# A change to a kernel

A Trainium2 kernel in raw Bass. Each change is traced through the code before it is run; then its result is given, and at the end why.

## The inputs

From the reference program:

~~~python
D_MODEL = 1024
BATCH = 1
SEQ = 512
DEPTH = 1
HEAD_DIM = 64
BRANCH_W = D_MODEL // 4
N_BRANCH = 4
N_HEADS = BRANCH_W // HEAD_DIM
SC_K = 3
SB_BLOCK = 128
SSM_GROUPS = 2
SSM_STATE = 64
SSM_CONV_K = 4
SSM_CHUNK = 256
SSM_CONV_DIM = BRANCH_W + 2 * SSM_GROUPS * SSM_STATE
MOBA_BLOCK = 256
MOBA_TOPK = 3
MOBA_QCHUNK = 128
SEQ_MULTIPLE = 256
FFN_HIDDEN = ((8 * D_MODEL + 3 * 256 - 1) // (3 * 256)) * 256
RMS_EPS = 1e-6
W_A_IN = 3 * BRANCH_W
W_B_IN = 3 * BRANCH_W
W_C_IN = BRANCH_W + SSM_CONV_DIM + N_HEADS
W_D_IN = 3 * BRANCH_W
W_G_IN = N_BRANCH * D_MODEL
IN_SPLITS = [W_A_IN, W_A_IN + W_B_IN, W_A_IN + W_B_IN + W_C_IN,
             W_A_IN + W_B_IN + W_C_IN + W_D_IN]
N_IN = W_A_IN + W_B_IN + W_C_IN + W_D_IN + W_G_IN
CHUNK = 64
EPS = 1e-6
ATT_HEADS = 16
ATT_KV_HEADS = 2
ATT_GROUP = ATT_HEADS // ATT_KV_HEADS
ATT_WIDTH = ATT_HEADS * HEAD_DIM
KV_WIDTH = ATT_KV_HEADS * HEAD_DIM
WINDOW = 128
WINDOW_CHUNKS = WINDOW // CHUNK
ROPE_THETA = 500000.0
def setup_inputs(seed=0):
    out = dict(first_inputs(seed))
    for name, value in second_inputs(seed + 1).items():
        if name != "x":
            out[name + "_2"] = value
    return out
def setup_inputs(seed=0):
    import zlib
    import numpy as np
    out = dict(_drawn_inputs(seed))
    spreads = {}
    factors = {'ssm_conv_b': 4.486,
     'ssm_norm_g': 6.155,
     'norm2_g': 4.616,
     'final_g': 2.75,
     'norm_g_2': 3.039,
     'b_merge_2': 24.563,
     'att_sinks_2': 64.0,
     'sg_b_2': 2.889,
     'sg_ln_g_2': 8.0,
     'sg_ln_b_2': 28.96}
    for name, (base, spread) in spreads.items():
        noise = np.random.default_rng([zlib.crc32(name.encode()), seed]).standard_normal(out[name].shape)
        drawn = base * np.exp(spread * noise) if base else spread * noise
        out[name] = __import__('jax').numpy.asarray(drawn.astype(out[name].dtype))
    for name, factor in factors.items():
        out[name] = (out[name] * factor).astype(out[name].dtype)
    return out
~~~

## The kernel

This version passes the check below. Parts that the changes do not touch are left out, as marked.

~~~python
import numpy as np
import concourse.bass as bass
from concourse import mybir
from contextlib import ExitStack
from dataclasses import dataclass
SEQ, DM = 512, 1024
P = 128
KD = DM // P
TT = SEQ // P
HEADS, DH = 4, 64
BW = HEADS * DH
FFN = 2816
# ... lines 13 to 17 left out
HALF = SEQ // 2
# ... lines 19 to 55 left out
def build_program(nc, x, par, cst1, cst2a, w_in, w_branch, w_o, w_gu, w_down, w_in2, sg_w, sg_b, ln_g,
# ... lines 57 to 62 left out
    with ctx:
# ... lines 64 to 67 left out
        def sem(name):
            if name not in sems:
                sems[name] = ctx.enter_context(nc.semaphore(name))
            return sems[name]
# ... lines 72 to 77 left out
        xT = place("xT", [P, KD, SEQ], 60)
        hh = place("hh", [P, KD, SEQ], 76, f32r)
        hl = place("hl", [P, KD, SEQ], 92, f32r)
# ... lines 81 to 171 left out
        y2h, y2l = hh, hl
# ... lines 173 to 177 left out
        u_hi = place("u_hi", [P, 3, 4, HALF], 48, f32r)
# ... lines 179 to 185 left out
        wa = [place(f"wa{f}", [P, 4, 512], Z0 + 32 + 8 * f) for f in range(2)]
        w_sum = place("w_sum", [P, 4, 512], Z0 + 92)
# ... lines 188 to 190 left out
        o_lo = [place(f"o_lo{i}", [P, 4, HALF], Z0 + at, f32r) for i, at in enumerate((80, 100, 64))]
        w_hi = [place(f"w_hi{i}", [P, 4, 512], Z0 + 16 * i, f32r) for i in range(2)]
        w_lo = [place(f"w_lo{i}", [P, 4, 512], Z0 + 16 * i + 8, f32r) for i in range(2)]
        xr = [place(f"xr{t}", [P, DM], Z0 + at) for t, at in enumerate((84, 88, 72, 76))]
# ... lines 195 to 199 left out
        ident = c1[:, 0:128]
# ... lines 201 to 259 left out
        def head_rows(h):
            return slice(64 * (h % 2), 64 * (h % 2) + 64)
# ... lines 262 to 284 left out
        n_o2 = n_gs + 8
        N_UNITS = n_o2
# ... lines 287 to 289 left out
        T_END = tiles_before(N_UNITS)
        SEVEN = []
# ... lines 292 to 352 left out
        def free_before(T):
            return T - 3
        def wide(t, s):
            return t[:, s].rearrange("p (k a) c -> p k (a c)", a=2)
        wb = [wide(raw, (n_o2 + 1 - f) % 2) for f in range(2)]
# ... lines 358 to 364 stand in the diff
        N_SEVEN = len(SEVEN)
        C_END = SEVEN[-1].c0 + sums_of(SEVEN[-1].kind)
        p1_s, p5_s, u2_s, v_s = (lambda t: y2[:, t, :]), (lambda t: y2[:, 2 + t, :]), (lambda t: y2[:, 4 + t, :]), (lambda t: y2[:, 6 + t, :])
        def kept(m):
            return slice(0, HALF if m < 4 else SEQ)
        K_GROUPS = (slice(0, 2), slice(2, 3), slice(3, 4))
        def later(ks):
            return slice(4 + ks.start, 4 + ks.stop)
        def raw_count(n):
            def dmas(m):
                return 2 if N_VV <= m < N_VV + 2 or n_b0 <= m < n_c0 or n_d0 <= m <= n_e0 else 1
            return 16 * sum(dmas(m) for m in range(n % 2, n + 1, 2))
        block = ctx.enter_context(nc.Block())
        @block.sync
        def _(sp):
# ... lines 380 to 382 left out
            def load(n, src, dst=None):
                sp.dma_start(raw[:, n % 2] if dst is None else dst, src).then_inc(sem(f"raw_in{n % 2}"), 16)
            def slot_free(n):
                if n >= 2:
                    sp.wait_ge(sem("lo_done"), 2 * (n - 1))
# ... lines 388 to 417 left out
            def stream(n0, count, sources):
                with sp.Fori(0, count // 2) as i:
                    for j in range(2):
# ... lines 421 to 424 left out
                        sp.wait_ge(sem("lo_done"), 2 * u + 2 * (n0 - 1))
                        for src, dst in parts:
                            sp.dma_start(dst, src).then_inc(sem(f"raw_in{slot}"), 16)
# ... lines 428 to 443 left out
                        sp.wait_ge(sem("tile_free"), tiles_before(8))
# ... lines 445 to 447 left out
                        sp.wait_ge(sem("tile_free"), tiles_before(12))
# ... lines 449 to 467 left out
                sp.wait_ge(sem("tile_free"), tiles_before(n0 + part))
# ... lines 469 to 475 left out
            def stream_pairs(n0, first, second):
                with sp.Fori(0, 4) as p:
                    for j, (w, c0) in enumerate((first, second)):
# ... lines 479 to 481 left out
                        sp.wait_ge(sem("lo_done"), 4 * p + 2 * (n0 + j - 1))
                        sp.dma_start(raw[:, slot], src).then_inc(sem(f"raw_in{slot}"), 16)
            def swap_rotary(p):
                sp.wait_ge(sem("tile_free"), tiles_before(n_qz + 2 * p) + 2)
# ... lines 486 to 514 left out
            for f in range(2):
                sp.dma_start(wa[f][:, :, :], cols(w_o2, f * 512, 512, 0, 4)).then_inc(sem("wT_in"), 16)
            stream(n_gs + 4, 4, both(tiles_of(w_so, 0)))
            for i, f in enumerate((1, 0)):
                slot_free(n_o2 + i)
                load(n_o2 + i, cols(w_o2, f * 512, 512, 4, 4), wb[f])
            sp.wait_ge(sem("y2_sum"), KD)
            sp.dma_start(fg2b[:, :], fg2_row.partition_broadcast(P)).then_inc(sem("c2_in"), 16)
            for t, h, done, count in ((2, 0, "out_dve", 1), (2, 1, "out_act", 1), (3, 0, "out_dve", 2), (3, 1, "out_act", 2),
                                      (0, 1, "out_dve", 3), (0, 0, "out_dve", 4), (1, 0, "out_act", 3), (1, 1, "out_dve", 5)):
                sp.wait_ge(sem(done), count)
                sp.dma_start(out[t * P:(t + 1) * P, h * 512:(h + 1) * 512], xr[t][:, h * 512:(h + 1) * 512]).then_inc(sem("o_out"), 16)
            sp.wait_ge(sem("o_out"), 128)
        @block.gpsimd
        def _(pool):
            def rest(n, s, with_b=False):
                pool.wait_ge(sem("hi_done"), n + 1)
# ... lines 532 to 534 left out
                for j in range(2):
# ... lines 536 to 538 left out
                    last.then_inc(sem("lo_done"), 1)
# ... lines 540 to 546 left out
            for j in range(2):
                if j == 1:
                    pool.wait_ge(sem("hi_done"), 1)
# ... lines 550 to 554 left out
                last.then_inc(sem("lo_done"), 1)
# ... lines 556 to 561 left out
            def first_rests(u):
                pool.wait_ge(sem("s_hi"), 5 * u.w + 1)
                plain_rest(u, A11, 0, 0)
                plain_rest(u, A12, 0, 1).then_inc(sem("lo_done"), 1)
            def fourth_rest(u):
                pool.wait_ge(sem("hi_done"), u.n + 1)
                pool.wait_ge(sem("s_made"), 3 * u.w + 3)
                plain_rest(u, A22, 1, 1).then_inc(sem("lo_done"), 1)
            def third_sum(u):
                pool.wait_ge(sem(f"raw_in{u.n % 2}"), raw_count(u.n))
                if u.w:
                    pool.wait_ge(sem("s3_lo"), u.w)
                nc.gpsimd.tensor_tensor(third_of(u), raw_block(u, 0, 0), raw_block(u, 1, 0), sub).then_inc(sem("s3_made"), 1)
# ... lines 575 to 581 left out
            def seven_group(units, after):
# ... lines 583 to 589 left out
                for u, nx in zip(units, units[1:] + [None]):
                    third_rest(u)
                    if nx:
                        if u.i:
                            pool.wait_ge(sem("c_sum"), u.c0)
# ... lines 595 to 605 left out
                rests(n0 + part + 1, HIDDEN[f + 1][0].n if f < len(FFN_PARTS) - 1 else n_e0)
            def no_product(u):
                return
            rests(n_e0, n_ga)
            pool.wait_ge(sem("t_made"), 5)
            seven_group(SECOND, no_product)
# ... lines 612 to 618 stand in the diff
                    pool.wait_ge(sem("mixed_ps"), KD)
                for k in range(4):
                    last = nc.gpsimd.tensor_tensor(low[:, k, :], block[:, k, :], as_f32(high[:, k, :]), sub)
                last.then_inc(sem("lo_done" if i else "first_block_lo"), 1)
            rests(n_gs + 5, n_gs + 6)
            block_rest(L_P1, wa[0])
            rests(n_gs + 6, N_UNITS)
            pool.wait_ge(sem("s_made"), 3 * N_SEVEN + 1)
            for k in range(4):
# ... lines 628 to 646 stand in the diff
                o = xr[t][:, h * 512:(h + 1) * 512]
                nc.gpsimd.tensor_tensor(o, o, fg2b[:, h * 512:(h + 1) * 512], mult).then_inc(sem("row_pre"), 1)
        MIX = {11: [("dt",)], 12: [("dtT",)], 13: [("xsT",)], 14: [("acs",)],
               15: [("cb", 0), ("mh1", 0), ("mask", 0), ("mhm", 0)], 16: [("mh1", 1), ("mh2", 0), ("mhm", 1)],
               18: [("mh2", 1), ("mh1", 2)], 19: [("cb", 1), ("mask", 1), ("mhm", 2)],
# ... lines 652 to 666 left out
        def _(pe):
            mm = nc.tensor.matmul
            def gemm_fm(T, n, s, xh, xl, kts, col, first, whi_=whi, wlo_=wlo, hooks=None, ready=None):
# ... lines 670 to 672 left out
                    pe.wait_ge(sem("tile_free"), free_before(T) if isinstance(T, int) else Tv - 3)
                else:
                    pe.wait_ge(sem("xg_kept"), T + 1)
                if first:
                    pe.wait_ge(sem("hi_done"), n + 1)
# ... lines 678 to 685 left out
                if whi_ is whi:
                    pe.wait_ge(sem("lo_done"), 2 * n + 1 + col // P)
# ... lines 688 to 692 left out
            def wide_unit(n, half, T0, hook):
                s = n % 2
                for t in range(TT):
                    o, tok = bank_of(T0 + t)[:, :], slice(t * P, (t + 1) * P)
                    if half == 0:
                        pe.wait_ge(sem("tile_free"), free_before(T0 + t))
                    if t == 0:
                        pe.wait_ge(sem("hi_done"), n + 1)
                    for i in range(4):
                        w = whi[:, s, 2 * i:2 * i + 2, :].rearrange("p a c -> p (a c)")
                        mm(o, hh[:, 4 * half + i, tok], w, start=(half == 0 and i == 0), stop=False)
                        mm(o, hl[:, 4 * half + i, tok], w, start=False, stop=False)
                    if t == 0:
                        pe.wait_ge(sem("lo_done"), 2 * n + 2)
                    for i in range(4):
                        w = wlo[:, s, 2 * i:2 * i + 2, :].rearrange("p a c -> p (a c)")
                        last = mm(o, hh[:, 4 * half + i, tok], w, start=False, stop=(half == 1 and i == 3))
# ... lines 710 to 714 left out
            def unit_fm(n, xh=hh, xl=hl, kts=KD, after=None, hooks=None, ready=None):
# ... lines 716 to 720 left out
            def unit_last_k(n, xh, xl, kts, ready, between=None, between_at=0, hooks=None):
                last_k, s = kts - 1, n % 2
                tiles = [(bank_of(tiles_before(n) + j), j * P) for j in range(2)]
                for j, (bank, col) in enumerate(tiles):
                    pe.wait_ge(sem("tile_free"), free_before(tiles_before(n) + j))
                    if j == 0:
                        pe.wait_ge(sem("hi_done"), n + 1)
# ... lines 728 to 735 left out
                    pe.wait_ge(sem("lo_done"), 2 * n + 1 + j)
# ... lines 737 to 746 left out
            def turn_in(m):
# ... lines 748 to 750 left out
                for t in range(TT):
                    last = nc.tensor.transpose(TURN[m][:, t * P:(t + 1) * P], xtm[:, t, m * P:(m + 1) * P], ident)
                last.then_inc(sem("xT_ps"), 1)
            def first_tile():
# ... lines 755 to 767 left out
                for k in range(KD):
# ... lines 769 to 773 left out
                    if k == KD - 2:
                        pe.wait_ge(sem("lo_done"), 1)
                    for i in {KD - 2: range(0, 4), KD - 1: range(4, KD - 1)}.get(k, ()):
                        mm(bank[:, :], wlo[:, 0, i, 0:P], hh[:, i, :], start=False, stop=False)
                    pe.wait_ge(sem("h_lo"), k + 1)
                    mm(bank[:, :], whi[:, 0, k, 0:P], hh[:, k, :], start=(k == 0), stop=False)
                    mm(bank[:, :], whi[:, 0, k, 0:P], hl[:, k, :], start=False, stop=False)
                mm(bank[:, :], wlo[:, 0, KD - 1, 0:P], hh[:, KD - 1, :], start=False, stop=True).then_inc(sem("tile_done"), 1)
            def st_dt():
                pe.wait_ge(sem("wdt"), 1)
                for k in range(KD):
                    o = M[0][32 * (k % 4):32 * (k % 4) + 32, :]
                    last = mm(o, wdt[:, k, :], xT[:, k, :], start=(k < 4), stop=(k >= 4), tile_position=(0, 32 * (k % 4)))
                last.then_inc(sem("dt_ps"), 1)
            def st_dtT():
                pe.wait_ge(sem("dt_f"), 1)
                for t in range(TT):
                    last = nc.tensor.transpose(M[0][:, t * P:(t + 1) * P], dtf[:, t * P:(t + 1) * P], ident)
                last.then_inc(sem("dt_ps"), 1)
            def st_xsT():
                pe.wait_ge(sem("silu"), 2)
                for b in range(2):
                    for i in range(2):
                        for f in range(2):
                            t = 2 * b + i
                            last = nc.tensor.transpose(M[1 + b][:, i * BW + f * P:i * BW + (f + 1) * P],
                                                       xs[:, f, t * P:(t + 1) * P], ident)
# ... lines 801 to 819 left out
            def st_mh1(h):
# ... lines 821 to 824 left out
                for t in range(TT):
                    sums = acs[:, t * HEADS + h:t * HEADS + h + 1].broadcast_to((P, P))
                    last = nc.tensor.transpose(M[3][:, t * P:(t + 1) * P], sums, ident)
# ... lines 828 to 845 left out
                    pe.wait_ge(sem("tile_free"), tiles_before(10))
# ... lines 847 to 882 left out
                    pe.wait_ge(sem("tile_free"), tiles_before(12))
# ... lines 884 to 893 left out
            def st_st2(h):
                pe.wait_ge(sem("st_act"), 4 * h + 4)
                for n in (0, 1, 3, 2):
                    b, o = RBANK[n]
                    for c in range(n, TT):
                        a = QREG[c][0] + n * P
                        last = nc.tensor.transpose(M[b][:, o + (c - n) * P:o + (c - n + 1) * P], stl[:, a:a + P], ident)
# ... lines 901 to 909 left out
            for n in range(N_A):
                def after(j, n=n):
                    if n == 1 and j == 0:
# ... lines 913 to 915 left out
                        for t in range(TT):
                            last = nc.tensor.transpose(M[0][:, t * P:(t + 1) * P], rcol[:, t:t + 1].broadcast_to((P, P)), ident)
# ... lines 918 to 921 left out
                elif n == 0:
                    first_tile()
                    gemm_fm(1, 0, 0, hh, hl, KD, P, True)
                else:
                    unit_fm(n, after=after)
            for i in range(N_B):
# ... lines 928 to 930 left out
                for j in range(2):
                    T = tiles_before(n) + 2 * j
                    gemm_fm(T, n, s, hh, hl, KD, j * P, j == 0)
# ... lines 934 to 940 left out
            def seven_products(u, x, ready):
                n, w, T = u.n, u.w, u.T
                left, right = slice(0, HALF), slice(HALF, SEQ)
                x_a12, x_s2, w_a22, w_s4 = (right, left, left, right) if u.kind == "hidden" else (left, right, right, left)
                def product(o, b, xi, lo_ready=None):
# ... lines 946 to 951 left out
                    if lo_ready:
                        pe.wait_ge(sem("lo_done"), lo_ready)
# ... lines 954 to 957 left out
                    pe.wait_ge(sem("tile_free"), T - 3)
                else:
                    pe.wait_ge(sem("p1_read"), w)
                pe.wait_ge(sem("s_hi"), 5 * w + 1)
                product(bank(u, Y)[:, left], A11, 0, 2 * n + 1).then_inc(sem("part_ps"), 1)
                if u.first:
                    pe.wait_ge(sem("tile_free"), T - (1 if u.kind == "hidden" else 2))
                else:
                    pe.wait_ge(sem("c_sum"), SEVEN[w - 1].c0 + 1)
                product(bank(u, X)[:, x_a12], A12, 1).then_inc(sem("part_ps"), 1)
                pe.wait_ge(sem("tile_free"), T - 1)
                pe.wait_ge(sem("s_lo"), 3 * w + 1)
                product(bank(u, Z)[:, left], S1, 3).then_inc(sem("part_ps"), 1)
                pe.wait_ge(sem("tile_free"), T)
                pe.wait_ge(sem("hi_done"), n + 1)
                product(bank(u, W)[:, w_a22], A22, 6, 2 * n + 2).then_inc(sem("part_ps"), 1)
                pe.wait_ge(sem("s_lo"), 3 * w + 2)
# ... lines 975 to 977 left out
                pe.wait_ge(sem("s_lo"), 3 * w + 3)
                product(bank(u, W)[:, w_s4], S4, 2).then_inc(sem("tile_done"), 1)
            def after_seven(u):
                pe.wait_ge(sem("p1_read"), u.w + 1)
                pe.wait_ge(sem("c_sum"), u.c0 + 1)
            def normed(xi, k):
                if xi < 3:
                    kt, tok = ((k, slice(0, HALF)), (k + 4, slice(0, HALF)), (k + 4, slice(HALF, SEQ)))[xi]
                    return hh[:, kt, tok], hl[:, kt, tok]
                return t_hi[:, xi - 3, k, :], t_lo[xi - 3][:, k, :]
            for f, (n0, part, h0) in enumerate(ffn_units):
                if f == 0:
# ... lines 990 to 994 left out
                    unit_last_k(n0, hh, hl, KD, ("h_lo", KD), sum_rows)
# ... lines 996 to 1006 left out
            unit_last_k(n_e0, hh, hl, KD, ("h_lo", 2 * KD))
            def turn_rows():
                pe.wait_ge(sem("R3"), 1)
                for t in range(TT):
                    last = nc.tensor.transpose(M[2][:, t * P:(t + 1) * P], R[:, t * P:(t + 1) * P], ident)
                last.then_inc(sem("r_ps"), 1)
            def turn_keys():
                pe.wait_ge(sem("rcol_read"), 1)
                pe.wait_ge(sem("tile_free"), tiles_before(n_e0) + 2)
                for t in range(TT):
                    last = nc.tensor.transpose(M[2][:, t * P:(t + 1) * P], wpt[:, 0, t * P:(t + 1) * P], ident)
# ... lines 1018 to 1021 left out
            def w_scores(v):
# ... lines 1023 to 1030 left out
                for e in range(2):
                    for i in range(2):
# ... lines 1033 to 1035 left out
                        for h in range(2):
                            r = slice(64 * h, 64 * h + 64)
# ... lines 1038 to 1040 left out
            def w_turn(s):
# ... lines 1042 to 1045 left out
                for h in range(2):
                    for kb_ in keys_of(c):
                        last = nc.tensor.transpose(M[2][:, (2 * h + kb_) * P:(2 * h + kb_ + 1) * P],
                                                   wp[:, s % 3, h, kb_ * P:(kb_ + 1) * P], ident)
# ... lines 1050 to 1073 left out
            for p in range(4):
                n = n_qz + 2 * p
                for u in range(2):
                    for j in range(2):
                        gemm_fm(tiles_before(n + u) + j, n + u, (n + u) % 2, hh, hl, KD, j * P, j == 0,
# ... lines 1079 to 1087 left out
            def normed_2(xi, k):
                if xi < 3:
                    kt, tok = ((k, slice(0, HALF)), (k + 4, slice(0, HALF)), (k + 4, slice(HALF, SEQ)))[xi]
                    return hh[:, kt, tok], hl[:, kt, tok]
                if xi == 6:
                    return hh[:, k, HALF:], hl[:, k, HALF:]
                return u_hi[:, xi - 3, k, :], u_lo[:, xi - 3, k, :]
# ... lines 1095 to 1110 left out
                if second_of(u)[0] == "u":
                    mixing(second_of(u)[1])
            after_seven(SECOND[-1])
            pe.wait_ge(sem("sg_lo"), KD)
            for p in range(4):
# ... lines 1116 to 1133 stand in the diff
                    tok = slice(t * P, (t + 1) * P)
                    for k in range(4):
                        mm(banks[t][:, :], xh[:, k, tok], high[:, k, :], start=(k == 0), stop=False)
                        mm(banks[t][:, :], xl[:, k, tok], high[:, k, :], start=False, stop=False)
                    if t == 0:
                        pe.wait_ge(sem(low[0]), low[1])
                    for k in range(4):
                        last = mm(banks[t][:, :], xh[:, k, tok], rest[:, k, :], start=False, stop=(k == 3))
                    last.then_inc(sem("last_ps"), 1)
                    if t == 0 and between:
                        between()
            def turn_pair(i):
                return lambda: (turn_input(i), turn_input(i + 1))
# ... lines 1147 to 1163 stand in the diff
            last_product(L_P3, B2, hh[:, 4:8, right], hl[:, 4:8, right], ("s_lo", SUM_LOW + 3))
            pe.wait_ge(sem("c_sum"), C_END + 2)
            last_product(L_P4, B3, hh[:, 0:4, right], hl[:, 0:4, right], ("lo_done", LOW + 3))
        @block.scalar
        def _(act):
            fn = nc.scalar.activation
            def split(n, i=0):
                if n >= N_UNITS:
                    return
                act.wait_ge(sem(f"raw_in{n % 2}"), 32 * i + raw_count(n))
# ... lines 1174 to 1181 left out
                fn(a(whi), a(raw), ACT.Copy).then_inc(sem("hi_done"), 1)
# ... lines 1183 to 1192 left out
            act.dma_start(ident, cst1[:, 0:P]).then_inc(sem("ident_in"), 16)
# ... lines 1194 to 1196 left out
            for m in range(KD):
# ... lines 1198 to 1202 left out
                fn(hh[:, m, :], TURN[m][:, :], ACT.Copy, scale=pcol("g1", m)).then_inc(sem("h_hi"), 1)
            act.wait_ge(sem("raw_in0"), 16)
            fn(whi[:, 0, :, P:], raw[:, 0, :, P:], ACT.Copy).then_inc(sem("hi_done"), 1)
            for m in (1, 2, 3, 7):
                act.wait_ge(sem("h_lo"), m + 1)
                fn(xT[:, m, :], TURN[m][:, :], ACT.Copy).then_inc(sem("x_kept"), 1)
# ... lines 1209 to 1308 left out
                            act.wait_ge(sem("tile_free"), tiles_before(5) + i - 3)
# ... lines 1310 to 1325 left out
                    act.wait_ge(sem("tile_free"), tiles_before(n) + 2 * j + 1)
# ... lines 1327 to 1332 left out
            for p in range(4):
                for j in range(2):
# ... lines 1335 to 1337 left out
                    act.wait_ge(sem("tile_free"), tiles_before(n_c0) + m + 1)
                    if m >= 2:
                        act.wait_ge(sem("acc"), m - 1)
                    fn(hh[:, m, :], xT[:, m, :], ACT.Copy, scale=pcol("g2", m)).then_inc(sem("h_hi"), 1)
                    fn(SQ0[m % 2][:, :], xT[:, m, :], ACT.Square).then_inc(sem("sq12"), 1)
                    fn(hn[:, m, :], xT[:, m, :], ACT.Copy, scale=pcol("g2", m)).then_inc(sem("hn"), 1)
# ... lines 1344 to 1351 left out
            def first_his(u):
                act.wait_ge(sem(f"raw_in{u.n % 2}"), raw_count(u.n))
# ... lines 1354 to 1363 left out
            def fourth_hi(u):
                if not u.first:
                    act.wait_ge(sem("part_ps"), 5 * u.w - 1)
                fn(part_of(whi, u, A22), raw_block(u, 1, 1), ACT.Copy).then_inc(sem("hi_done"), 1)
            def sum_hi(u, b):
# ... lines 1369 to 1380 left out
                elif b == S3:
                    act.wait_ge(sem("s3_made"), u.w + 1)
# ... lines 1383 to 1389 left out
            def first_product(u):
                act.wait_ge(sem("part_ps"), 5 * u.w + 1)
                if u.w:
                    act.wait_ge(sem("c_sum"), SEVEN[u.w - 1].c0 + 1)
                dst = p1_t if u.kind == "hidden" else p1_u
                fn(dst[:, :], bank(u, Y)[:, 0:HALF], ACT.Copy).then_inc(sem("p1_read"), 1)
            def split_after(u):
                n = u.n + 1
                act.wait_ge(sem(f"raw_in{n % 2}"), raw_count(n))
                act.wait_ge(sem("part_ps"), 5 * u.w + 4)
                fn(whi[:, n % 2], raw[:, n % 2], ACT.Copy).then_inc(sem("hi_done"), 1)
# ... lines 1401 to 1429 left out
            def gate_silu(u):
                act.wait_ge(sem("c_sum"), u.c0 + 3)
# ... lines 1432 to 1436 left out
            for f, (n0, part, h0) in enumerate(ffn_units):
# ... lines 1438 to 1442 left out
                        act.wait_ge(sem("tile_free"), tiles_before(n0) + h + 1)
                        fn(fg_t[:, (n0 + h) % 2, :], fg_t[:, (n0 + h) % 2, :], ACT.Silu).then_inc(sem("gate_act"), 1)
                    def first_hidden_hi(h):
                        act.wait_ge(sem("tile_free"), tiles_before(n0) + h + 3)
# ... lines 1447 to 1459 left out
                for m in range(KD):
                    n = n0 + part + m // 2
                    act.wait_ge(sem("tile_free"), tiles_before(n) + m % 2 + 1)
                    if m >= 2:
                        act.wait_ge(sem("acc"), KD + 2 * (m - 1))
                    fn(hh[:, m, :], xT[:, m, :], ACT.Copy, scale=fgng[:, m:m + 1]).then_inc(sem("h_hi"), 1)
                    if m % 2 and m < KD - 1:
                        split(n + 2)
                    fn(SQ1[m % 2][:, :], xT[:, m, :], ACT.Square)
                    fn(SQ2[m % 2][:, :], xT[:, m, :], ACT.Square, scale=pcol("fg", m)).then_inc(sem("sq12"), 1)
# ... lines 1470 to 1521 left out
                act.wait_ge(sem("tile_free"), tiles_before(n_qz + m // 2 * 2 + 1) + m % 2 + 1)
# ... lines 1523 to 1547 left out
                act.wait_ge(sem("tile_free"), tiles_before(n_vs + 4))
# ... lines 1549 to 1557 left out
                act.wait_ge(sem("tile_free"), T)
                fn(y2[:, m, :], bank_of(T)[:, :], ACT.Copy).then_inc(sem("tile_free"), 1)
# ... lines 1560 to 1563 left out
            for i in range(3):
                fn(u_hi[:, i], u_sum[:, i], ACT.Copy).then_inc(sem("t_hi"), 1)
            act.wait_ge(sem("ln_var"), 2)
            fn(lrs, lrs, ACT.Sqrt).then_inc(sem("ln_rs"), 1)
            for high, src in zip(quadrants(hh), quadrants(hn2)):
# ... lines 1569 to 1582 left out
                    act.wait_ge(sem("tile_free"), u.T + 2)
# ... lines 1584 to 1597 left out
            seven_group(SECOND, second_act, second_out)
            act.preload_act_table_set(EXP_LN)
            def y2_high(m):
                act.wait_ge(sem("y2_sum"), m + 1)
                fn(y2h[:, m, kept(m)], y2[:, m, kept(m)], ACT.Copy).then_inc(sem("y2_hi"), 1)
            def keep_input(i):
# ... lines 1604 to 1610 stand in the diff
                ks = K_GROUPS[g]
                act.wait_ge(sem("t_made"), 8 + g)
                fn(u_hi[:, 1, ks], o_sum[1][:, ks], ACT.Copy).then_inc(sem("t_hi"), 1)
                fn(u_hi[:, 2, ks], o_sum[2][:, ks], ACT.Copy).then_inc(sem("t_hi"), 1)
                fn(y2h[:, ks, HALF:], y2[:, ks, HALF:], ACT.Copy).then_inc(sem("t_hi"), 1)
            def keep_product(count, done, dst, banks, t):
                act.wait_ge(sem("last_ps"), done + t)
                fn(dst(t), banks[t][:, :], ACT.Copy).then_inc(sem("p1_read"), 1)
            squares = [0]
            def square_row(t, h, done):
                act.wait_ge(sem("c_sum"), C_END + done)
                if squares[0]:
                    act.wait_ge(sem("row_sq"), squares[0])
                squares[0] += 1
                fn(sq_junk[:, :], xr[t][:, h * 512:(h + 1) * 512], ACT.Square, accum_out=row_sq[:, t, h:h + 1]).then_inc(sem("row_sq"), 1)
# ... lines 1626 to 1630 left out
            def row_out(t, h, root, pre):
                act.wait_ge(sem("R2"), root)
                act.wait_ge(sem("row_pre"), pre)
                o = xr[t][:, h * 512:(h + 1) * 512]
# ... lines 1635 to 1637 left out
            act.wait_ge(sem("c_sum"), C_END)
            block_high(L_P1, wa[0])
            y2_high(0)
            y2_high(1)
            split(n_gs + 6)
            y2_high(2)
            y2_high(3)
            split(n_gs + 7)
            act.wait_ge(sem("t_made"), 7)
            fn(u_hi[:, 0], o_sum[0][:, :, :], ACT.Copy).then_inc(sem("t_hi"), 1)
            y2_high(4)
            act.wait_ge(sem("s_made"), 3 * N_SEVEN + 1)
            act.wait_ge(sem("tile_done"), T_END - 2)
            block_high(L_P5, w_sum)
            y2_high(5)
            sum_highs(0)
            y2_high(6)
            act.wait_ge(sem("raw_in%d" % ((n_o2 + 1) % 2)), raw_count(n_o2 + 1))
# ... lines 1656 to 1684 stand in the diff
            row_root(2, 0)
            square_row(3, 0, 10)
            row_root(3, 0)
            row_out(2, 1, 2, 7)
            square_row(0, 1, 11)
            row_root(0, 1)
            row_out(3, 1, 3, 8)
            square_row(1, 1, 12)
# ... lines 1693 to 1695 left out
        def _(dve):
# ... lines 1697 to 1711 left out
                ins.then_inc(sem("tile_free"), 1)
                dve.wait_ge(sem("tile_free"), T + 1)
# ... lines 1714 to 1717 left out
                last.then_inc(sem("tile_free"), 1)
# ... lines 1719 to 1721 left out
            for m in range(KD):
                dve.wait_ge(sem("h_hi"), m + 1)
                stt(out=hl[:, m, :], in0=TURN[m][:, :], scalar=pcol("g1", m), in1=as_f32(hh[:, m, :]),
                    op0=ALU.mult, op1=ALU.subtract).then_inc(sem("h_lo"), 1)
                for g in {1: (0,), KD - 1: (4, 5, 6)}.get(m, ()):
                    v.tensor_copy(xT[:, g, :], TURN[g][:, :]).then_inc(sem("xg_kept"), 1)
# ... lines 1728 to 1940 left out
                    tt(g, G[T % 4][:, :], R[:, :], ALU.mult).then_inc(sem("tile_free"), 1)
# ... lines 1942 to 1945 left out
                            .then_inc(sem("tile_free"), 1)
                    else:
                        stt(out=g, in0=g, scalar=1.0, in1=G[(T + 1) % 4][:, :], op0=ALU.add, op1=ALU.mult)\
                            .then_inc(sem("tile_free"), 1)
                        dve.wait_ge(sem("tile_free"), T + 2)
# ... lines 1951 to 1966 left out
            def add_residual(T, m):
                tile_ready(T)
                tt(xT[:, m, :], xT[:, m, :], G[T % 4][:, :], ALU.add).then_inc(sem("tile_free"), 1)
# ... lines 1970 to 1995 left out
            def add_down(T, m):
                tile_ready(T)
                link(tt(G[T % 4][:, :], G[T % 4][:, :], R[:, :], ALU.mult))
                tt(xT[:, m, :], xT[:, m, :], G[T % 4][:, :], ALU.add).then_inc(sem("tile_free"), 1)
# ... lines 2000 to 2002 left out
                tt(fg_t[:, n % 2, :], G[T % 4][:, :], R[:, :], ALU.mult).then_inc(sem("tile_free"), 1)
# ... lines 2004 to 2007 left out
                tt(fu_t[:, n % 2, :], G[T % 4][:, :], fg_t[:, n % 2, :], ALU.mult).then_inc(sem("tile_free"), 1)
# ... lines 2009 to 2011 left out
            def weight_sums(u):
                at = 3 * u.w
                dve.wait_ge(sem(f"raw_in{u.n % 2}"), raw_count(u.n))
# ... lines 2015 to 2019 left out
            def sum_rest(u, b):
                hi = {S1: 2, S2: 3, S4: 5}[b]
                dve.wait_ge(sem("s_hi"), 5 * u.w + hi)
                tt(part_of(wlo, u, b), sum_view(u, b), as_f32(part_of(whi, u, b)), ALU.subtract).then_inc(sem("s_lo"), 1)
            def scaled_sums(u):
                dve.wait_ge(sem("tile_free"), u.T + 2)
                tt(gate_of(u), gate_of(u), R[:, :], ALU.mult).then_inc(sem("c_sum"), 1)
# ... lines 2027 to 2032 left out
            def seven_group(units, after_1, after_2, held, after_3=lambda u: None):
                if units is not HIDDEN[0]:
                    sum_rest(units[0], S2)
                for u, nx in zip(units, units[1:] + [None]):
# ... lines 2037 to 2055 left out
                    dve.wait_ge(sem("p1_read"), w + 1)
                    dve.wait_ge(sem("part_ps"), 5 * w + 5)
                    tt(pair(U2, 5 + at) if hidden else pair2(o, V2), halves_of(bank(u, X)[:, :]),
                       (p1_t if hidden else p1_u)[:, :].unsqueeze(1).broadcast_to((P, 2, HALF)), ALU.add).then_inc(sem("c_sum"), 1)
                    if nx:
                        sum_rest(nx, S2)
                    dve.wait_ge(sem("c_sum"), u.c0 + 1)
                    dve.wait_ge(sem("tile_done"), u.T + 1)
                    tt(sev[:, U3, :] if hidden else parts2[:, V3, :], bank(u, Z)[:, HALF:], sev[:, U2, :] if hidden else parts2[:, V2, :],
                       ALU.add).then_inc(sem("c_sum"), 1)
                    dve.wait_ge(sem("c_sum"), u.c0 + 2)
                    tt(pair(U4, 4 + at) if hidden else pair2(o + 3, V4), bank(u, Z)[:, 0:HALF].unsqueeze(1).broadcast_to((P, 2, HALF)),
                       pair(U2, U3) if hidden else pair2(V3, V2), ALU.add).then_inc(sem("tile_free"), 1)
# ... lines 2069 to 2073 left out
                dve.wait_ge(sem("tile_free"), u.T + 1)
                dve.wait_ge(sem("tile_done"), u.T + 2)
                if u.kind == "hidden":
                    tt(pair(3 + at, 6 + at), halves_of(bank(u, W)[:, :]), pair(U3, U4), ALU.add).then_inc(sem("tile_free"), 1)
                else:
                    o = out_of(u)
                    tt(pair2(o + 1, o + 2), halves_of(bank(u, W)[:, :]), pair2(V4, V3), ALU.add).then_inc(sem("tile_free"), 1)
# ... lines 2081 to 2101 left out
                    dve.wait_ge(sem("tile_free"), T0 + KD)
# ... lines 2103 to 2141 left out
            last.then_inc(sem("tile_free"), 1)
            tile_ready(T + 1)
            tt(wpt[:, 0, :], G[(T + 1) % 4][:, :], R[:, :], ALU.mult).then_inc(sem("tile_free"), 1)
# ... lines 2145 to 2157 left out
                dve.wait_ge(sem("tile_free"), tiles_before(n_e0) + 1)
# ... lines 2159 to 2211 left out
            for p in range(4):
# ... lines 2213 to 2217 left out
                    tt(rope_q[:, j, :], bank_of(T)[:, :], cs2[:, 0, :], ALU.mult).then_inc(sem("tile_free"), 1)
# ... lines 2219 to 2229 left out
                def scale_x(j):
                    m = 2 * p + j
                    stt(out=xT[:, m, :], in0=xT[:, m, :], scalar=pcol("fg", m), in1=r1[:, :], op0=ALU.mult, op1=ALU.mult)\
# ... lines 2233 to 2265 left out
                            .then_inc(sem("tile_free"), 1)
                        dve.wait_ge(sem("tile_free"), T + 1)
# ... lines 2268 to 2285 left out
            def normed_input():
                for k in range(KD):
                    if k == 4:
                        layer_norm_means()
                    last = stt(out=hn2[:, k, :], in0=xT[:, k, :], scalar=pcol("ng2", k), in1=r2[:, :], op0=ALU.mult, op1=ALU.mult)
# ... lines 2291 to 2298 left out
            def input_rests():
                for i in range(3):
                    dve.wait_ge(sem("t_hi"), i + 5)
                    tt(u_lo[:, i], u_sum[:, i], as_f32(u_hi[:, i]), ALU.subtract).then_inc(sem("t_lo"), 1)
            def split_rest(i):
                dve.wait_ge(sem("t_hi"), i + 8)
                tt(quadrants(hl)[i], quadrants(hn2)[i], as_f32(quadrants(hh)[i]), ALU.subtract).then_inc(sem("t_lo"), 1)
# ... lines 2306 to 2317 left out
            dve.wait_ge(sem("s_lo"), 3 * SECOND[0].w + 1)
# ... lines 2319 to 2365 left out
                tt(g, bank_of(T)[:, :], g, ALU.mult).then_inc(sem("tile_free"), 1)
                dve.wait_ge(sem("tile_free"), T + 1)
# ... lines 2368 to 2377 left out
            def late_rests(g):
                ks = K_GROUPS[g]
                dve.wait_ge(sem("t_hi"), 15 + 3 * g)
                for i in (1, 2):
                    tt(o_lo[i][:, ks], o_sum[i][:, ks], as_f32(u_hi[:, i, ks]), ALU.subtract).then_inc(sem("t_lo"), 1)
                tt(y2l[:, ks, HALF:], y2[:, ks, HALF:], as_f32(y2h[:, ks, HALF:]), ALU.subtract).then_inc(sem("t_lo"), 1)
            def block_sum(i, a, b, op):
                if i:
                    dve.wait_ge(sem("s_lo"), 3 * N_SEVEN + i)
# ... lines 2387 to 2393 stand in the diff
                gated_tile(m)
                gated_rest(m)
            dve.wait_ge(sem("y2_sum"), 4)
            dve.wait_ge(sem("wT_in"), 48)
            dve.wait_ge(sem("raw_in%d" % (n_o2 % 2)), raw_count(n_o2))
            block_sum(0, wa[1], wb[1], ALU.add)
# ... lines 2400 to 2403 left out
            tt(o_lo[0][:, :, :], o_sum[0][:, :, :], as_f32(u_hi[:, 0]), ALU.subtract).then_inc(sem("t_lo"), 1)
# ... lines 2405 to 2409 left out
            late_rests(0)
            late_sums(1)
            block_rest(L_P5)
            block_sum(1, w_sum, wa[0], ALU.subtract)
            gated_tile(7)
# ... lines 2415 to 2422 stand in the diff
            def combine(dst, a, b, done=0):
                if done:
                    dve.wait_ge(sem("last_ps"), done)
                tt(dst, a, b, ALU.add).then_inc(sem("c_sum"), 1)
            def first_squares(i, rows, h):
                dve.wait_ge(sem("row_sq"), 2 * i + 2)
                ts(row_b[:, rows], row_sq[:, rows, h], 1.0 / DM, EPS, ALU.mult, ALU.add).then_inc(sem("row_b"), 1)
            def row_out(t, h, root):
                dve.wait_ge(sem("R2"), root)
                o = half_of(t, h)
# ... lines 2433 to 2447 stand in the diff
                last = tt(half_of(2 + t, 0), u2_s(t), half_of(2 + t, 0), ALU.add)
            link(last)
            for t in range(2):
                combine(v_s(t), B1[t][:, :], u2_s(t), 9 + t)
            dve.wait_ge(sem("c_sum"), C_END + 6)
            for t in range(2):
                dve.wait_ge(sem("row_pre"), 4 + 2 * t)
                combine(half_of(2 + t, 1), v_s(t), p5_s(t))
            for t in range(2):
                last = tt(half_of(t, 1), v_s(t), half_of(t, 1), ALU.add)
            link(last)
            combine(half_of(2, 0), B2[0][:, :], half_of(2, 0), 11)
            first_squares(1, slice(2, 4), 1)
            combine(half_of(3, 0), B2[1][:, :], half_of(3, 0), 12)
# ... lines 2462 to 2464 left out
            combine(half_of(0, 1), B3[0][:, :], half_of(0, 1), 13)
            row_out(0, 1, 4)
            combine(half_of(1, 1), B3[1][:, :], half_of(1, 1), 14)
# ... lines 2468 to 2494 left out
        np.full((P, 1), EPS, np.float32)], axis=1))
# ... lines 2496 to 2511 left out
~~~

## The check

Each version is built for the chip and then run in the instruction-level simulator with its race detector on. The run must end, and the outputs must be finite and agree with the reference within bounds. A version can fail by a data race, a semaphore race, a deadlock, NaN or inf, wrong values, a read of memory that it has not written, or a refusal by the build. The simulator fills memory that was never written with NaN and refuses most reads of bytes that still belong to an earlier tile. The race detector takes semaphore waits and drains, with what follows from them, as order. Queue order serves between TensorE's matmuls and transposes, except in the row-tile case below; on another engine it does not order a compute instruction's write after an earlier compute instruction's read, whatever the distance. It also counts as data races, when nothing orders them, two engines on one PSUM bank and 32-partition quadrant, reads included; two matmuls from different row tiles of one tiling mode into one bank and quadrant; and two Pool instructions in which different Q7 cores both read or both write the same 16 partitions, the cores being counted from each operand's start partition. A wait on an engine's compute instruction covers its earlier compute instructions. Most reads of SBUF or PSUM bytes last written under another tensor's name are refused, padding included.

## Change 1, to the kernel above

~~~diff
--- before.py
+++ after.py
@@ -358,7 +358,8 @@
         W_SLOT = [(wide(whi, n_o2 % 2), wide(wlo, n_o2 % 2)), (wide(whi, (n_o2 + 1) % 2), wide(wlo, (n_o2 + 1) % 2)),
                   (w_hi[0], w_lo[0]), (w_hi[1], w_lo[1]), (x_hi, x_lo)]
         L_P1, L_P5, L_P2, L_P6, L_P7, L_P3, L_P4 = range(7)
-        LAST_SLOT = (4, 0, 1, 2, 3, 0, 1)
+        LAST_SLOT = (4, 0, 1, 2, 3, 1, 0)
+        HIGH_AT = (0, 1, 2, 4, 3, 6, 5)
         B1, B2 = M[0:2], M[2:4]
         B3, B4 = [[bank_of(T_END + 2 * i + t) for t in range(2)] for i in range(2)]
         TURNS = ((2, 0), (2, 1), (0, 0), (0, 1), (1, 0), (1, 1), (3, 0), (3, 1))
@@ -612,7 +613,7 @@
             def block_rest(i, block):
                 high, low = W_SLOT[LAST_SLOT[i]]
                 if i:
-                    pool.wait_ge(sem("hi_done"), N_UNITS + i)
+                    pool.wait_ge(sem("hi_done"), N_UNITS + HIGH_AT[i])
                 else:
                     pool.wait_ge(sem("first_block_hi"), 1)
                     pool.wait_ge(sem("sg_lo"), KD)
@@ -628,19 +629,19 @@
                 last = nc.gpsimd.tensor_tensor(wa[1][:, k, :], wa[0][:, k, :], wa[1][:, k, :], sub)
             last.then_inc(sem("s3_made"), 1)
             block_rest(L_P2, wb[0])
+            block_rest(L_P7, wa[1])
+            block_rest(L_P4, wb[1])
             pool.wait_ge(sem("o_copied"), 8)
             for t in range(2):
                 pool.wait_ge(sem("p1_read"), N_SEVEN + 1 + t)
                 o = xr[t][:, 0:512]
                 nc.gpsimd.tensor_tensor(o, o, p1_s(t), ALU.add).then_inc(sem("row_pre"), 1)
-            block_rest(L_P7, wa[1])
             for t in range(2):
                 pool.wait_ge(sem("p1_read"), N_SEVEN + 3 + t)
                 o = xr[2 + t][:, 0:512]
                 nc.gpsimd.tensor_tensor(o, o, p5_s(t), ALU.add).then_inc(sem("row_pre"), 1)
                 pool.wait_ge(sem("row_pre"), 3 + 2 * t)
                 nc.gpsimd.tensor_tensor(p5_s(t), p5_s(t), xr[2 + t][:, 512:], ALU.add).then_inc(sem("row_pre"), 1)
-            block_rest(L_P4, wb[1])
             pool.wait_ge(sem("c2_in"), 80)
             for t, h, count in ((2, 1, 3), (3, 1, 4), (1, 0, 2)):
                 pool.wait_ge(sem("row_sq"), count)
@@ -1116,18 +1117,17 @@
                 unit_fm(n_gs + 4 + p, sgh, sgl)
             def turn_input(i):
                 t, h = TURNS[i]
-                if i < 4:
-                    pe.wait_ge(sem("tile_free"), T_END if i > 1 else T_END - 2)
+                if i < 2:
+                    pe.wait_ge(sem("p1_read"), N_SEVEN + 1 + i)
                 else:
-                    pe.wait_ge(sem("o_copied"), i - 3)
-                bank = (B3 + B4)[i % 4]
+                    pe.wait_ge(sem("o_copied"), i - 1)
                 for c in range(4):
-                    last = nc.tensor.transpose(bank[:, c * P:(c + 1) * P], xT[:, 4 * h + c, t * P:(t + 1) * P], ident)
+                    last = nc.tensor.transpose(B1[i % 2][:, c * P:(c + 1) * P], xT[:, 4 * h + c, t * P:(t + 1) * P], ident)
                 last.then_inc(sem("o_ps"), 1)
             def last_product(i, banks, xh, xl, low, between=None):
                 high, rest = W_SLOT[LAST_SLOT[i]]
                 if i:
-                    pe.wait_ge(sem("hi_done"), N_UNITS + i)
+                    pe.wait_ge(sem("hi_done"), N_UNITS + HIGH_AT[i])
                 else:
                     pe.wait_ge(sem("first_block_hi"), 1)
                 for t in range(2):
@@ -1147,17 +1147,17 @@
             LOW, SUM_LOW = 2 * N_UNITS, 3 * N_SEVEN
             left, right = slice(0, HALF), slice(HALF, SEQ)
             pe.wait_ge(sem("y2_lo"), 4)
-            last_product(L_P1, B1, hh[:, 0:4, left], hl[:, 0:4, left], ("first_block_lo", 1), turn_pair(0))
-            turn_pair(2)()
+            last_product(L_P1, B1, hh[:, 0:4, left], hl[:, 0:4, left], ("first_block_lo", 1))
             pe.wait_ge(sem("t_lo"), 12)
-            last_product(L_P5, B2, u_hi[:, 0], o_lo[0], ("s_lo", SUM_LOW + 1), turn_pair(4))
-            turn_pair(6)()
+            last_product(L_P5, B2, u_hi[:, 0], o_lo[0], ("s_lo", SUM_LOW + 1))
+            turn_pair(0)()
             pe.wait_ge(sem("y2_lo"), KD)
-            pe.wait_ge(sem("o_copied"), 6)
-            last_product(L_P2, B3, hh[:, 4:8, left], hl[:, 4:8, left], ("lo_done", LOW + 1))
+            pe.wait_ge(sem("tile_free"), T_END)
+            last_product(L_P2, B3, hh[:, 4:8, left], hl[:, 4:8, left], ("lo_done", LOW + 1), turn_pair(2))
+            turn_pair(4)()
             pe.wait_ge(sem("t_lo"), 21)
+            last_product(L_P6, B4, u_hi[:, 1], o_lo[1], ("s_lo", SUM_LOW + 2), turn_pair(6))
             pe.wait_ge(sem("o_copied"), 8)
-            last_product(L_P6, B4, u_hi[:, 1], o_lo[1], ("s_lo", SUM_LOW + 2))
             pe.wait_ge(sem("p1_read"), N_SEVEN + 2)
             last_product(L_P7, B1, u_hi[:, 2], o_lo[2], ("lo_done", LOW + 2))
             pe.wait_ge(sem("p1_read"), N_SEVEN + 4)
@@ -1604,7 +1604,7 @@
                 t, h = TURNS[i]
                 act.wait_ge(sem("o_ps"), i + 1)
                 act.wait_ge(sem("last_ps"), 2)
-                fn(xr[t][:, h * 512:(h + 1) * 512], (B3 + B4)[i % 4][:, :], ACT.Copy).then_inc(sem("o_copied"), 1)
+                fn(xr[t][:, h * 512:(h + 1) * 512], B1[i % 2][:, :], ACT.Copy).then_inc(sem("o_copied"), 1)
             def block_high(i, block):
                 fn(W_SLOT[LAST_SLOT[i]][0][:, :, :], block[:, :, :], ACT.Copy).then_inc(sem("hi_done" if i else "first_block_hi"), 1)
             def sum_highs(g):
@@ -1656,29 +1656,33 @@
             act.wait_ge(sem("tile_done"), T_END)
             block_high(L_P2, wb[0])
             sum_highs(1)
+            act.wait_ge(sem("s3_made"), N_SEVEN + 1)
+            block_high(L_P7, wa[1])
             act.wait_ge(sem("t_lo"), 15)
             keep_product(1, 1, p1_s, B1, 0)
+            y2_high(7)
+            keep_product(2, 1, p1_s, B1, 1)
             act.wait_ge(sem("s_made"), 3 * N_SEVEN + 2)
             block_high(L_P6, w_sum)
-            y2_high(7)
-            keep_product(2, 1, p1_s, B1, 1)
-            for i in range(6):
-                keep_input(i)
             sum_highs(2)
-            keep_input(6)
-            keep_input(7)
-            act.wait_ge(sem("s3_made"), N_SEVEN + 1)
-            block_high(L_P7, wa[1])
+            keep_input(0)
+            keep_input(1)
+            act.wait_ge(sem("last_ps"), 4)
+            block_high(L_P4, wb[1])
+            keep_input(2)
+            keep_input(3)
             act.wait_ge(sem("t_lo"), 21)
             keep_product(3, 3, p5_s, B2, 0)
             keep_product(4, 3, p5_s, B2, 1)
-            square_row(0, 0, 1)
-            square_row(1, 0, 2)
+            keep_input(4)
+            keep_input(5)
             act.wait_ge(sem("s_made"), 3 * N_SEVEN + 3)
-            act.wait_ge(sem("last_ps"), 4)
+            act.wait_ge(sem("last_ps"), 6)
             block_high(L_P3, w_sum)
-            act.wait_ge(sem("last_ps"), 6)
-            block_high(L_P4, wb[1])
+            keep_input(6)
+            keep_input(7)
+            square_row(0, 0, 3)
+            square_row(1, 0, 4)
             square_row(2, 1, 7)
             square_row(3, 1, 8)
             square_row(2, 0, 9)
@@ -2387,7 +2391,7 @@
                 tt(w_sum[:, :, :], a[:, :, :], b[:, :, :], op).then_inc(sem("s_made"), 1)
             def block_rest(i):
                 high, low = W_SLOT[LAST_SLOT[i]]
-                dve.wait_ge(sem("hi_done"), N_UNITS + i)
+                dve.wait_ge(sem("hi_done"), N_UNITS + HIGH_AT[i])
                 tt(low[:, :, :], w_sum[:, :, :], as_f32(high[:, :, :]), ALU.subtract).then_inc(sem("s_lo"), 1)
             seven_group(SECOND, lambda u: None, mixed_before, (), mixed_after)
             for m in range(4):
@@ -2415,8 +2419,10 @@
             late_rests(1)
             gated_rest(7)
             late_sums(2)
+            late_rests(2)
             block_rest(L_P6)
-            late_rests(2)
+            dve.wait_ge(sem(f"raw_in{(n_o2 + 1) % 2}"), raw_count(n_o2 + 1))
+            block_sum(2, wb[0], w_sum, ALU.subtract)
             dve.wait_ge(sem("o_copied"), 8)
             def half_of(t, h):
                 return xr[t][:, h * 512:(h + 1) * 512]
@@ -2433,15 +2439,13 @@
                 stt(out=o, in0=o, scalar=rcol[:, t:t + 1], in1=fg2b[:, h * 512:(h + 1) * 512], op0=ALU.mult, op1=ALU.mult)\
                     .then_inc(sem("out_dve"), 1)
             for t in range(2):
-                dve.wait_ge(sem("row_pre"), 1 + t)
-                combine(half_of(t, 0), B3[t][:, :], half_of(t, 0), 5 + t)
-            dve.wait_ge(sem(f"raw_in{(n_o2 + 1) % 2}"), raw_count(n_o2 + 1))
-            block_sum(2, wb[0], w_sum, ALU.subtract)
-            first_squares(0, slice(0, 2), 0)
-            for t in range(2):
                 dve.wait_ge(sem("p1_read"), N_SEVEN + 1 + t)
                 combine(u2_s(t), B4[t][:, :], p1_s(t), 7 + t)
             block_rest(L_P3)
+            for t in range(2):
+                dve.wait_ge(sem("row_pre"), 1 + t)
+                combine(half_of(t, 0), B3[t][:, :], half_of(t, 0), 5 + t)
+            first_squares(0, slice(0, 2), 0)
             dve.wait_ge(sem("c_sum"), C_END + 4)
             for t in range(2):
                 dve.wait_ge(sem("row_pre"), 3 + 2 * t)
~~~

### Trace

1. Hunks in order.
- Tables: `LAST_SLOT` swaps the slots of P3 and P4 (P3 to 1, P4 to 0). `HIGH_AT = (0, 1, 2, 4, 3, 6, 5)` is new.
- Pool `block_rest`: `hi_done` target becomes `N_UNITS + HIGH_AT[i]`.
- Pool tail: the rests of P7 and P4 move ahead of the `row_pre` additions.
- PE `turn_input`: banks become `B1[i % 2]`, with waits on `p1_read` and `o_copied`.
- PE `last_product`: `HIGH_AT`.
- PE sequence: the turns move to after P5, inside and after P2, and inside P6. A `tile_free` wait precedes P2, and `o_copied` 8 moves to before P7.
- ACT `keep_input`: reads `B1[i % 2]`.
- ACT sequence: highs in the order P5, P2, P7, P6, P4, P3, with the copies and squares shuffled.
- DVE `block_rest`: `HIGH_AT`.
- DVE: `late_rests(2)` before `block_rest(L_P6)`; `block_sum(2)` moves up.
- DVE: the B4 combines and `block_rest(L_P3)` now precede the B3 combines and `first_squares(0)`.

2. `hi_done` numbers. `L_P1, L_P5, L_P2, L_P6, L_P7, L_P3, L_P4 = range(7)`. ACT issues P5, P2, P7, P6, P4, P3, giving N+1 to N+6. `HIGH_AT` gives P5 1, P2 2, P6 4, P7 3, P3 6, P4 5. All agree.

3. `lo_done` and `s_lo`. Pool now runs P2, P7, P4, giving LOW+1, +2, +3. PE waits LOW+1 for P2, +2 for P7 and +3 for P4. DVE runs P5, P6, P3, giving SUM_LOW+1, +2, +3, and PE waits for the same. Both close.

4. Slot reuse. PE order is P1, P5, P2, P6, P7, P3, P4, so `last_ps` is 2, 4, 6, 8, 10, 12, 14 at their ends. P4 takes P5's slot 0, and ACT waits `last_ps` 4 before `block_high(L_P4, wb[1])`. P3 takes P2's slot 1, and ACT waits `last_ps` 6 before it. The low halves are written after `hi_done` N+5 and N+6, which carry those waits. Closed.

5. `w_sum`. Is it overwritten while P6's high part is being read? `block_sum(2)` waits `s_lo` 3·N_SEVEN+2, from `block_rest(L_P6)`, which waited `hi_done` N+4, posted by ACT's copy. `wb[0]` is raw slot (n_o2+1)%2, and its `raw_in` wait moved along with the sum. ACT reads `w_sum` for P3 after `s_made` 3·N_SEVEN+3. Closed.

6. P7's early high copy reads `wa[1]` after `s3_made` N_SEVEN+1, the Pool subtraction. It writes `w_hi[1]` at Z0+16 to Z0+24 KiB, earlier than before, though after `tile_done` T_END. Earlier owners of those bytes stand in lines left out, so this point stays open.

7. Turns in B1. Turn 0 waits `p1_read` N_SEVEN+1, and turn 1 waits +2. Those are ACT's copies of B1[0] and B1[1] out of P1. Turn i from 2 on waits `o_copied` i-1: turn 2 waits for copy 0 (count 1, same bank), turn 5 for copy 3 (count 4), turn 7 for copy 5 (count 6). P7 writes B1 after `o_copied` 8. Closed. ACT waits `o_ps` i+1 before each copy.

8. Does the new order deadlock? PE after P5 needs `p1_read` N_SEVEN+1. ACT needs `s3_made` (Pool, no need of turns) and `t_lo` 15 (DVE `late_rests(0)`, fed by `sum_highs(0)`). `y2_high(7)` needs `gated_tile(7)`, which DVE reaches after `block_rest(L_P5)`. DVE `late_rests(2)` needs `sum_highs(2)`; ACT reaches it after `s_made` 3·N_SEVEN+2, already issued. Copies 0 and 1 follow. P4's high part needs `last_ps` 4, already reached. PE P2 with turns 2 and 3 needs copies 0 and 1. Turns 4 and 5 need copies 2 and 3. ACT then needs `t_lo` 21, copies 4 and 5, `s_made` +3 and `last_ps` 6. PE P6 needs `hi_done` N+4 and `s_lo` +2, and turns 6 and 7 need copies 4 and 5. Copies 6 and 7 release DVE's `o_copied` 8, Pool's, and PE's P7. No cycle.

9. Combine counts on DVE. Old order: B3 combines first, `combine(half_of(t, 0), B3[t][:, :], half_of(t, 0), 5 + t)`, giving `c_sum` C_END+1 and +2; then the B4 combines, +3 and +4. New order: `combine(u2_s(t), B4[t][:, :], p1_s(t), 7 + t)` gives +1 and +2. After `block_rest(L_P3)` the B3 combines give +3 and +4. ACT follows this: `square_row(0, 0, 3)` and `square_row(1, 0, 4)`. The later `C_END + 4` wait still covers all four.

10. Other users of `c_sum` from C_END on: PE has, just after the hunk and untouched,
`pe.wait_ge(sem("c_sum"), C_END + 2)`
`last_product(L_P4, B3, hh[:, 0:4, right], ...)`.
In the old order, +2 meant that both B3 banks had been read. Now +2 means that B4 was read. P4's first matmul has `start=(k == 0)` into `B3[0]`, while `combine(half_of(0, 0), B3[0], ...)` is the third increment.

11. Does another wait order that read before P4's write? P3 waits `s_lo` SUM_LOW+3, posted by `block_rest(L_P3)`, which DVE issues before the B3 combines, so it does not cover them. `hi_done` N+6 comes from `block_high(L_P3, w_sum)`, which ACT issues before `square_row(0, 0, 3)`, so ACT had not yet waited for +3. `hi_done` N+5 is earlier still. `lo_done` LOW+3 is waited for inside P4, after its first eight matmuls into `B3[0]`; Pool posts it from `block_rest(L_P4, wb[1])`, before its `row_pre` additions, so it does not cover the combine either. `p1_read` N_SEVEN+4 is ACT's B2 copy. For `B3[1]` there is likewise nothing. The body of `last_product` is fully printed and holds no further wait.

12. So a TensorE write and a VectorE read of one PSUM bank, in all quadrants, are unordered. The Trainium skill's PSUM page says such access is not arbitrated and must be guarded by bank and quadrant with a semaphore. The combine also waits `row_pre` 1+t, which Pool posts only after P2, P7 and P4's rests, `o_copied` 8 and its own addition; a late read could even see P4's sums. P4's values would then be wrong too, but the missing order holds on every schedule.

13. Remaining places. P2 into B3 and P6 into B4 come after `tile_free` T_END, so the gate tiles are read. P3 into B2 comes after `p1_read` N_SEVEN+4. `u2_s` (y2 rows 4 and 5) is overwritten after `last_ps` 7, where PE had waited for `t_lo` 21, and ACT's `sum_highs` are behind that. These close.

14. Weighing: the stale `C_END + 2` before P4 is certain from printed lines. Wrong values would only follow from the same missing order, and the `w_hi[1]` bytes are only an open point. The forecast is a data race on the B3 banks between P4's matmuls and the DVE combines of P2's result.

Verdict before the run: it fails with a data race (chance of passing: 4 in 100).

### Result

The version failed with a data race.

~~~text
PsumBankConflict: PSUM bank conflict (core 0): PE WRITE(gemm2) and the earlier DVE READ(gemm2) both use PSUM bank 2, partitions 0-31, and nothing orders them: the earlier instruction is DVE instruction #1247 and engine PE is only synchronized with DVE instructions through #1246.
Prior Instruction I-14658 : DVE TensorTensor wait:S[last_ps]>=5 out=[dt.float32@xr0_179_set:[[1024, 128], [1, 512]]] in=[dt.float32@gemm2_set:[[512, 128], [1, 512]], dt.float32@xr0_179_set:[[1024, 128], [1, 512]]] op=AluOpType.add  update:S[c_sum]++1
Current Instruction I-10069 :  PE Matmult wait:S[hi_done]>=108 out=[dt.float32@gemm2_set:[[512, 128], [1, 512]]] in=[dt.float32r@whi_50_set+2048:[[4096, 128], [1, 512]], dt.float32r@hh_56_set+256:[[4096, 128], [1, 128]]] start_tensor_calc=True stop_tensor_calc=False tile_size=(128, 128) tile_position=(0, 0) 
~~~

## Trying a fix

Steps 10 and 11 found this fault. The prior instruction, with `last_ps` >= 5, is `combine(half_of(0, 0), B3[0], ...)`. The current matmul, with `hi_done` >= 108 (`N_UNITS + 5`), opens P4 in bank 2, guarded only by the stale `C_END + 2`.

~~~diff
--- before.py
+++ after.py
@@ -1163,5 +1163,5 @@
             pe.wait_ge(sem("p1_read"), N_SEVEN + 4)
             last_product(L_P3, B2, hh[:, 4:8, right], hl[:, 4:8, right], ("s_lo", SUM_LOW + 3))
-            pe.wait_ge(sem("c_sum"), C_END + 2)
+            pe.wait_ge(sem("c_sum"), C_END + 4)
             last_product(L_P4, B3, hh[:, 0:4, right], hl[:, 0:4, right], ("lo_done", LOW + 3))
         @block.scalar
~~~

Count `C_END + 4` is posted by the second B3 combine, so both bank reads precede P4. Those combines need P2, P6, the `row_pre` additions and P3's rest, none of which needs P4, so no cycle appears. The other printed `c_sum` targets match the new order. The risk is a fault hidden so far, such as the earlier copy into `w_hi[1]` against owners in left-out lines. That leaves passing likely. Chance of passing: 88 in 100.

The patched version passed the check.

The patched version passed, which bears out the stale count as the only fault the check met; it was not run on a chip. Waiting for `C_END + 4` cures the race, since both B3 reads now precede P4. It keeps every part of the change and gives up only a start of P4 before the B3 combines.

## Why change 1 failed

The deciding rule, that two engines on one bank and quadrant must be ordered, is in the check's text and in the Trainium skill's PSUM page. That page says the hardware does not arbitrate and colliding reads mostly return wrong data. Before change 1 the B3 combines were the first two increments after `C_END`, so `C_END + 2` protected both banks. A chip lacks the order too and can be harmed if the accesses overlap or P4 runs first; not run there.

The trace in hindsight. The forecast was right. Steps 10 and 11 decided it: the renumbered `c_sum` and the absence of any other wait before P4.

Step 12 is false in "P4's values would then be wrong too". A late or colliding read spoils what DVE adds into `half_of(0, 0)` or `half_of(1, 0)`, not P4's own sums, which TensorE writes and DVE only reads.

Step 6 left open the earlier owners of the `w_hi[1]` bytes, in lines left out. The patched version keeps that early copy and passes, so the doubt is settled for the simulator. The same holds for the order without a cycle in step 8 and the B1 turns in step 7; the repair only raises the count of a wait on PE.

To carry over. When a change reorders increments of a counting semaphore on one engine, list every wait on that semaphore on all engines, untouched ones included, and recount which instruction each target now stands for. For a PSUM bank that is reused, check that the target, or another wait before the first new write, covers the last read of that bank.
